# A change to a kernel

A Trainium2 kernel in Tile for eight cores. Each change is traced through the code before it is run; then its result is given, and at the end why.

## The inputs

From the reference program:

~~~python
D_MODEL = 1024
BATCH = 1
SEQ = 1024
DEPTH = 1
GMLP_WIDTH = D_MODEL
GMLP_GROUPS = 8
GMLP_GROUP_DIM = GMLP_WIDTH // GMLP_GROUPS
GMLP_CHUNK = 128
HGRN_HEADS = 8
HGRN_DK = 128
HGRN_DV = D_MODEL // HGRN_HEADS
HGRN_KEY_WIDTH = HGRN_HEADS * HGRN_DK
HGRN_VAL_WIDTH = HGRN_HEADS * HGRN_DV
HGRN_CHUNK = 64
HGRN_SCALE = HGRN_DK ** -0.5
N_BRANCHES = 2
D_FF = -(-(8 * D_MODEL) // (3 * 256)) * 256
IN_SIZES = (GMLP_WIDTH, GMLP_WIDTH, HGRN_KEY_WIDTH, HGRN_KEY_WIDTH,
            HGRN_VAL_WIDTH, HGRN_VAL_WIDTH, D_MODEL, D_MODEL)
IN_WIDTH = sum(IN_SIZES)
NORM_EPS = 1e-6
kernel_name = "gmlp_hgrn2_gated_hybrid_block"
_drawn_inputs = setup_float32
def setup_float32(seed: int = 0) -> dict:
    key = jax.random.key(0)
    ks = jax.random.split(key, 16)
    f32 = jnp.float32
    def normal(k, shape, scale):
        return jax.random.normal(k, shape, f32) * scale
    return {
        "x": normal(ks[0], (BATCH, SEQ, D_MODEL), 1.0),
        "norm_mix_g": 1.0 + normal(ks[1], (DEPTH, D_MODEL), 0.05),
        "w_in": normal(ks[2], (DEPTH, D_MODEL, IN_WIDTH), D_MODEL ** -0.5),
        "gmlp_ln_g": 1.0 + normal(ks[3], (DEPTH, GMLP_WIDTH), 0.05),
        "gmlp_ln_b": normal(ks[4], (DEPTH, GMLP_WIDTH), 0.02),
        "gmlp_w_s": normal(ks[5], (DEPTH, GMLP_GROUPS, GMLP_CHUNK, GMLP_CHUNK), GMLP_CHUNK ** -0.5),
        "gmlp_b_s": 1.0 + normal(ks[6], (DEPTH, GMLP_GROUPS, GMLP_CHUNK), 0.1),
        "hgrn_lb_table": normal(ks[7], (DEPTH + 1, HGRN_KEY_WIDTH), 0.5),
        "hgrn_norm_g": 1.0 + normal(ks[8], (DEPTH, HGRN_DV * HGRN_HEADS), 0.05),
        "w_branch_a": normal(ks[9], (DEPTH, GMLP_WIDTH, D_MODEL), GMLP_WIDTH ** -0.5),
        "w_branch_b": normal(ks[10], (DEPTH, HGRN_VAL_WIDTH, D_MODEL), HGRN_VAL_WIDTH ** -0.5),
        "w_out": normal(ks[11], (DEPTH, D_MODEL, D_MODEL), D_MODEL ** -0.5),
        "norm_ffn_g": 1.0 + normal(ks[12], (DEPTH, D_MODEL), 0.05),
        "w_gate_up": normal(ks[13], (DEPTH, D_MODEL, 2 * D_FF), D_MODEL ** -0.5),
        "w_down": normal(ks[14], (DEPTH, D_FF, D_MODEL), D_FF ** -0.5),
        "norm_final_g": 1.0 + normal(ks[15], (D_MODEL,), 0.05),
    }
def setup_float32(seed=0):
    import zlib
    import numpy as np
    out = dict(_drawn_inputs(seed))
    spreads = {}
    factors = {'gmlp_ln_g': 4.974,
     'gmlp_ln_b': 24.535,
     'hgrn_norm_g': 3.755,
     'gmlp_b_s': 2.959,
     'norm_ffn_g': 2.784}
    for name, (base, spread) in spreads.items():
        noise = np.random.default_rng([zlib.crc32(name.encode()), seed]).standard_normal(out[name].shape)
        drawn = base * np.exp(spread * noise) if base else spread * noise
        out[name] = __import__('jax').numpy.asarray(drawn.astype(out[name].dtype))
    for name, factor in factors.items():
        out[name] = (out[name] * factor).astype(out[name].dtype)
    return out
def setup_inputs():
    return {k: jnp.asarray(v).astype(jnp.bfloat16) for k, v in setup_float32(0).items()}
~~~

## The kernel

This version passes the check below. Parts that the changes do not touch are left out, as marked.

~~~python
import math
import concourse.bass as bass
import concourse.tile as tile
from concourse import mybir
from concourse.kernels.custom_comms.operand import get_peer_info
from concourse.libnrt import PhysicalAddress, logical_to_physical_core_id
F32 = mybir.dt.float32
BF16 = mybir.dt.bfloat16
ACTF = mybir.ActivationFunctionType
ALU = mybir.AluOpType
ALL = ("core_a", "core_b", "hbm")
EPS = 1e-6
S, D, P = 1024, 1024, 128
NT = S // P
KO = D // P
DFF = 2816
NB = 11
OWN_FIRST = 5
def rank_pa(arm, r):
    base = arm.logical - arm.logical % 8
    return PhysicalAddress.from_phys(logical_to_physical_core_id(base + r, arm.node_id_4), node_id=arm.node_id_4)
def input_shard_spec():
    return {
        "x": (None, ALL, None),
        "gmlp_ln_g": (None, ALL),
        "gmlp_ln_b": (None, ALL),
        "gmlp_w_s": (None, ALL, None, None),
        "gmlp_b_s": (None, ALL, None),
        "hgrn_lb_table": (None, ALL),
        "hgrn_norm_g": (None, ALL),
        "w_down": (None, None, ("core_b", "hbm")),
        "norm_final_g": (("core_b", "hbm"),),
    }
def kernel(tc, ins, outs):
# ... lines 35 to 43 left out
    def after(inst, on):
        tc.add_manual_dep(inst.ins, on.ins.name,
                          mybir.DependencyInfo(mybir.DependencyClass.Sync, mybir.DependencyReason.DATA),
                          reason="keep the DMA queues short around exchanges")
    from contextlib import ExitStack
    with ExitStack() as es:
# ... lines 50 to 53 left out
        def mm_ps(shape=(P, 512), dt=F32, name="mm"):
            return pmm.tile(list(shape), dt, name=name, tag="mm", bufs=4)
        def tp_ps(shape=(P, 1024), dt=BF16, name="tp"):
            return pmm.tile(list(shape), dt, name=name, tag="tp", bufs=2)
        def sm_ps(shape=(P, 512), dt=F32, name="sm"):
            return pmm.tile(list(shape), dt, name=name, tag="sm", bufs=2)
        def q8(shape, name):
            return big.tile(list(shape), BF16, name=name, tag="q8", bufs=6)
        wq = [q8((P, KO, 4, P), f"wq{h}") for h in range(2)]
        xTa = [q8((P, 4, 8 * P), f"xT{h}") for h in range(2)]
        XP = ((0, 1), (1, 1), (2, 1), (3, 1), (4, 2), (6, 2))
# ... lines 65 to 67 left out
        xT_mine = cst.tile([P, KO, P], BF16, name="xTm")
        st_mine = cst.tile([P, NT, 2], F32, name="st_mine")
        st_all = cst.tile([P, 8, NT, 2], F32, name="st_all")
        gt_mine = cst.tile([P, 8, 256], BF16, name="gt_mine")
        gt_all = cst.tile([P, 8, 256], BF16, name="gt_all")
        aT_mine = cst.tile([P, 8, P], BF16, name="aT_mine")
        aT_all = cst.tile([P, 8, P], BF16, name="aT_all")
        oT_mine = cst.tile([P, 8, P], BF16, name="oT_mine")
        oT_all = cst.tile([P, 8, P], BF16, name="oT_all")
        ET = mybir.EngineType
# ... lines 78 to 80 left out
        cc = es1.enter_context(
            tc.collective(
                replica_groups=[list(range(8))],
                shared_outs=[xTa[0][:], xTa[1][:], st_all[:], gt_all[:], aT_all[:], oT_all[:]],
                sems=4 + len(XP),
            )
# ... lines 87 to 89 left out
        PARTS = [3, 2, 0, 5, 1, 4, 6, 7]
        def wslot(slot):
            return wq[slot // 4][:, :, slot % 4, :]
        def load_w(slot, pid):
            return nc.sync.dma_start(
                out=wslot(slot),
                in_=w_in[:, :, PARTS[slot], bass.ds(pid, 1), :].rearrange("p ko o c -> p ko (o c)"),
            )
        vec = cst.tile([32, P], BF16, name="vec")
        nc.vector.memset(vec[:], 0.0)
        warm = cst.tile([P, 512], BF16, name="warm")
        nc.vector.memset(warm[:], 0.0)
        vecg = cst.tile([8, P], BF16, name="vecg")
        xown = cst.tile([P, D], BF16, name="xown")
        XC = 640
# ... lines 105 to 108 left out
        dum = cst.tile([P, 1], F32, name="dum")
        nc.scalar.activation(dum[:], warm[:, 0:1], ACTF.Sqrt)
        nc.sync.dma_start(out=vecg[:], in_=ins["norm_mix_g"].rearrange("o (k c) -> (o k) c", c=P))
        for arm in tc.SwitchCoreId([ET.SP]):
            for slot in (0, 1):
                load_w(slot, arm.logical % 8)
        pid = nc.sync.partition_id()
# ... lines 116 to 124 left out
        ident = cst.tile([P, P], BF16, name="ident")
# ... lines 126 to 128 left out
        mhalf = cst.tile([P, NT], F32, name="mhalf")
        nc.gpsimd.memset(mhalf[:], -0.5)
        wps_ = mm_ps()
        def keep_warm(n, cols=512):
            for _ in range(n):
                nc.tensor.matmul(wps_[:, 0:cols], lhsT=warm[:, 0:P], rhs=warm[:, 0:cols], start=True, stop=True)
        def rsqrt(out_t, ms):
            n = out_t.shape[1]
            nc.gpsimd.tensor_tensor(out=out_t[:], in0=ms, in1=mhalf[:, 0:n], op=ALU.pow)
# ... lines 138 to 140 left out
        g_mix = cst.tile([P, 8], F32, name="g_mix")
        ss = cst.tile([P, 2], F32, name="ss")
        sq = s1.tile([P, D], BF16, name="sq")
# ... lines 144 to 146 left out
        rx = cst.tile([P, 1], F32, name="rx")
# ... lines 148 to 151 left out
        xs = s1.tile([P, D], BF16, name="xs")
# ... lines 153 to 169 left out
        ones = cst.tile([P, P], BF16, name="ones")
        x_sent = nc.gpsimd.memset(ones[:], 1.0)
        for i in range(len(XP)):
            cc.wait_inc(s_x[i], incs[i], acquire=[xpc[i]])
        vps = tp_ps((P, 32), BF16)
        nc.tensor.transpose(vps[:], vec[:], ident[0:32, 0:32])
        vt = cst.tile([P, 32], F32, name="vt")
# ... lines 177 to 184 left out
        wsr = cst.tile([P, P], BF16, name="wsr")
        after(nc.sync.dma_start(out=wsr[:], in_=ins["gmlp_w_s"][0, 0]), x_sent)
        bsr = cst.tile([1, P], BF16, name="bsr")
        after(nc.sync.dma_start(out=bsr[:], in_=ins["gmlp_b_s"][0]), x_sent)
        lnb = cst.tile([P, P], BF16, name="lnb")
        after(nc.sync.dma_start(out=lnb[:], in_=ins["gmlp_ln_b"][0:1, :].to_broadcast([P, P])), x_sent)
        def load(out, in_, depth=3):
            d = nc.sync.dma_start(out=out, in_=in_)
            after(d, loads[-depth])
            loads.append(d)
            return d
        wa, wb, wo = [wts.tile([P, KO, D], BF16, name=nm) for nm in ("wa", "wb", "wo")]
        for t, src in ((wa, wa_d), (wb, wb_d), (wo, wo_d)):
            for h in range(8):
                load(t[:, h : h + 1, :], src[:, h : h + 1, :])
        fing = cst.tile([P, 256], BF16, name="fing")
        load(fing[:], ins["norm_final_g"].rearrange("(o d) -> o d", o=1).to_broadcast([P, 256]))
        gus = []
        def load_gu(j, on=None):
            n = 256 if j < 5 else 128
            t = q8((P, KO, 2, n), f"gu{j}")
            for kh in range(2):
                ks = slice(kh * 4, kh * 4 + 4)
                for tt in range(2):
                    d = load(t[:, ks, tt, :],
                             gu_d[:, ks, tt, bass.ds(par, 1), j * 256 : j * 256 + n].rearrange("p k m n -> p k (m n)"), 2 if j == 3 else 4 if j < 3 else 3)
                    if on is not None and kh == 0 and tt == 0:
                        after(d, on)
            gus.append(t)
        th = s1.tile([P, S], F32, name="th")
        uT = s1.tile([P, S], BF16, name="uT")
        gs = s1.tile([P, S], BF16, name="gs")
        vg = s1.tile([P, NT, P], BF16, name="vg")
        iv = s1.tile([P, NT, P], BF16, name="iv")
        bst = s1.tile([P, NT, 6], F32, name="bst")
        def proj_k(ps, slot, h, ks):
            for k in ks:
                nc.tensor.matmul(ps[:].rearrange("p (r c) -> p r c", r=4), lhsT=wslot(slot)[:, k, :],
                                 rhs=xk[k][:, 4 * h : 4 * h + 4, :],
                                 start=(k == 0), stop=(k == KO - 1))
        def projT(slot, h):
            ps = mm_ps()
            proj_k(ps, slot, h, range(KO))
            return ps
        def u_half(h):
            ps = projT(2, h)
            nc.scalar.activation(uT[:, h * 512 : h * 512 + 512], ps[:], ACTF.Gelu_apprx_tanh)
        def g_act(h):
            ps = projT(3, h)
            thg = s1.tile([P, 512], F32, name="thg", bufs=2)
            nc.scalar.activation(thg[:], ps[:], ACTF.Tanh, scale=0.5)
            return ps, thg
        def g_mul(h, ps, thg):
            nc.vector.scalar_tensor_tensor(out=gs[:, h * 512 : h * 512 + 512], in0=thg[:], scalar=1.0, in1=ps[:],
                                           op0=ALU.add, op1=ALU.mult)
        def rows(c2, s0):
            ps = mm_ps((P, 2, 256))
            for e in range(2):
                c = 2 * c2 + e
                for k in range(KO):
                    nc.tensor.matmul(ps[:, e, :], lhsT=xk[k][:, c, :],
                                     rhs=wq[1][:, k, s0 : s0 + 2, :],
                                     start=(k == 0), stop=(k == KO - 1))
            return ps
        def v_evac(c2, ps):
            nc.scalar.activation(vg[:, 2 * c2 : 2 * c2 + 2, :], ps[:, :, 0:128], ACTF.Gelu_apprx_tanh)
        def iv_evac(c2, ps):
            nc.vector.tensor_copy(out=iv[:, 2 * c2 : 2 * c2 + 2, :], in_=ps[:, :, 128:256])
        A = s1.tile([P, 16, 64], F32, name="A")
        Dm = s1.tile([P, 16, 64], F32, name="Dm")
        qin = s1.tile([P, S], BF16, name="qin")
        kin = s1.tile([P, S], BF16, name="kin")
        kT = s1.tile([P, NT, P], BF16, name="kT")
        def hgrn_decay(h, lf):
            c8 = slice(h * 8, h * 8 + 8)
            nc.vector.tensor_tensor_scan(out=A[:, c8, :].rearrange("p a b -> p (a b)"),
                                         data0=rst[:].rearrange("p a b -> p (a b)"),
                                         data1=lf[:], initial=0.0, op0=ALU.mult, op1=ALU.add)
            nc.vector.tensor_tensor(out=Dm[:, c8, :], in0=A[:, c8, :],
                                    in1=A[:, c8, 31:32].to_broadcast([P, 8, 64]), op=ALU.subtract)
        def k_half(h):
            kk = s1.tile([P, 512], F32, name="kk", bufs=2)
            nc.gpsimd.tensor_scalar(out=kk[:], in0=th[:, h * 512 : h * 512 + 512], scalar1=nc1[:], scalar2=c1[:],
                                    op0=ALU.mult, op1=ALU.add)
            return kk
        def hgrn_exp(h):
            dmf = Dm[:, h * 8 : h * 8 + 8, :].rearrange("p a b -> p (a b)")
            E2 = s1.tile([P, 512], F32, name="E2", bufs=2)
            nc.scalar.activation(E2[:], dmf, ACTF.Exp, scale=-1.0)
            E1 = s1.tile([P, 512], F32, name="E1", bufs=2)
            nc.scalar.activation(E1[:], dmf, ACTF.Exp, bias=lnsc[:])
            return E1, E2
        def kq_in(h, gates, q):
            sl = slice(h * 512, (h + 1) * 512)
            kk, (E1, E2) = gates
            nc.vector.tensor_tensor(out=kin[:, sl], in0=kk[:], in1=E2[:], op=ALU.mult)
            nc.vector.tensor_tensor(out=qin[:, sl], in0=q[:], in1=E1[:], op=ALU.mult)
        def f_act(h, ps):
            nc.scalar.activation(th[:, h * 512 : h * 512 + 512], ps[:], ACTF.Tanh, scale=0.5)
        def lf_act(h):
            lf = s1.tile([P, 512], F32, name="lf", bufs=2)
            nc.scalar.activation(lf[:], th[:, h * 512 : h * 512 + 512], ACTF.Ln, scale=c1[:], bias=c0[:])
            return lf
        def k_tr(h):
            tp = tp_ps((P, 4, P))
            for c in range(4):
                t0 = (h * 4 + c) * P
                nc.tensor.transpose(tp[:, c, :], kin[:, t0 : t0 + P], ident[:])
            return tp
        def k_ev(h, tp):
            nc.scalar.copy(out=kT[:, h * 4 : h * 4 + 4, :], in_=tp[:])
        def k_t(h):
            k_ev(h, k_tr(h))
        hg05 = cst.tile([P, 1], F32, name="hg05")
        nc.vector.tensor_scalar(out=hg05[:], in0=vt[:, 17:18], scalar1=0.5, scalar2=None, op0=ALU.mult)
        dl = cst.tile([P, 1], F32, name="dl")
        nc.vector.tensor_sub(out=dl[:], in0=vt[:, 18:19], in1=vt[:, 19:20])
        thl = cst.tile([P, 1], F32, name="thl")
        nc.scalar.activation(thl[:], dl[:], ACTF.Tanh, scale=0.5)
        lb = cst.tile([P, 1], F32, name="lb")
        nc.vector.tensor_scalar(out=lb[:], in0=thl[:], scalar1=0.5, scalar2=0.5, op0=ALU.mult, op1=ALU.add)
        c1 = cst.tile([P, 1], F32, name="c1")
        nc.vector.tensor_scalar(out=c1[:], in0=lb[:], scalar1=-0.5, scalar2=0.5, op0=ALU.mult, op1=ALU.add)
        c0 = cst.tile([P, 1], F32, name="c0")
        nc.vector.tensor_add(out=c0[:], in0=lb[:], in1=c1[:])
        nc1 = cst.tile([P, 1], F32, name="nc1")
        nc.vector.tensor_scalar(out=nc1[:], in0=c1[:], scalar1=-1.0, scalar2=None, op0=ALU.mult)
        epst = cst.tile([P, 1], F32, name="epst")
        nc.vector.memset(epst[:], EPS)
        lnsc = cst.tile([P, 1], F32, name="lnsc")
        nc.vector.memset(lnsc[:], -0.5 * math.log(128.0))
        rst = cst.tile([P, 8, 64], F32, name="rst")
        nc.vector.memset(rst[:], 1.0)
        nc.vector.memset(rst[:, :, 0:1], 0.0)
        scT = [cst.tile([P, 4, P], BF16, name=f"scT{h}") for h in range(2)]
        nc.vector.memset(scT[0][:], 0.0)
        nc.vector.memset(scT[1][:], 0.0)
        msk_f = cst.tile([P, P], F32, name="msk_f")
        nc.gpsimd.memset(msk_f[:], 1.0)
        nc.gpsimd.affine_select(out=msk_f[:], in_=msk_f[:], pattern=[[1, P]], compare_op=ALU.is_ge,
                                fill=0.0, base=0, channel_multiplier=-1)
        nc.gpsimd.memset(msk_f[0:64, 64:128], 0.0)
        msk = cst.tile([P, 4, P], mybir.dt.uint8, name="msk")
        for i in range(4):
            nc.gpsimd.tensor_copy(out=msk[:, i, :], in_=msk_f[:])
        keep_warm(4)
        f = [mm_ps() for _ in range(2)]
# ... lines 332 to 341 left out
        lf = [lf_act(h) for h in range(2)]
        nc.scalar.activation(dum[:], epst[:], ACTF.Exp)
        kk = [k_half(h) for h in range(2)]
        hgrn_decay(0, lf[0])
# ... lines 346 to 351 left out
        gexp = cst.tile([P, 16], F32, name="gexp")
        nc.vector.tensor_copy(out=gexp[:], in_=Dm[:, :, 63])
        nc.vector.tensor_add(out=gexp[:, 0:15], in0=gexp[:, 0:15], in1=A[:, 1:16, 31])
        gl = cst.tile([P, 16], F32, name="gl")
        nc.scalar.activation(gl[:], gexp[:], ACTF.Exp)
        vi.append(rows(2, 0))
        k_t(0)
# ... lines 359 to 367 left out
        wsT0 = cst.tile([P, P], BF16, name="wsT0")
        nc.vector.tensor_copy(out=wsT0[:], in_=wps[:])
        wsT = cst.tile([P, P], BF16, name="wsT")
        nc.gpsimd.affine_select(out=wsT[:], in_=wsT0[:], pattern=[[1, P]], compare_op=ALU.is_ge,
                                fill=0.0, base=0, channel_multiplier=-1)
        Us = [None] * 16
        state = [None]
        def p_mm(g):
            pp = [sm_ps((P, 4, P)) for _ in range(2)]
            for c in range(8 * g, min(8 * g + 8, 15)):
                b, r0 = c // 2, (c % 2) * 64
                nc.tensor.matmul(pp[c % 2][:, b % 4, :], lhsT=kT[r0 : r0 + 64, b, :], rhs=iv[r0 : r0 + 64, b, :],
                                 start=True, stop=True)
            return pp
        def chain(g, pp, between=()):
            between = list(between)
            for c in range(8 * g, min(8 * g + 8, 15)):
                pc = pp[c % 2][:, (c // 2) % 4, :]
                Vn = s1.tile([P, P], F32, name="V", bufs=4)
                if state[0] is None:
                    nc.vector.tensor_copy(out=Vn[:], in_=pc)
                else:
                    nc.vector.scalar_tensor_tensor(out=Vn[:], in0=state[0][:], scalar=gl[:, c - 1 : c],
                                                   in1=pc, op0=ALU.mult, op1=ALU.add)
                state[0] = Vn
                U = s1.tile([P, P], BF16, name="U", bufs=15)
                if c % 2 == 0 or c > 7:
                    nc.scalar.activation(U[:], Vn[:], ACTF.Copy, scale=gl[:, c : c + 1])
                else:
                    nc.gpsimd.tensor_scalar(out=U[:], in0=Vn[:], scalar1=gl[:, c : c + 1], scalar2=None, op0=ALU.mult)
                Us[c + 1] = U
                for _ in range(3 if c >= 12 else 0):
                    if between:
                        between.pop(0)()
        def scores(h):
            sc = mm_ps((P, 4, P))
            for c in range(4):
                t0 = (h * 4 + c) * P
                nc.tensor.matmul(sc[:, c, :], lhsT=kin[:, t0 : t0 + P], rhs=qin[:, t0 : t0 + P],
                                 start=True, stop=True)
            nc.vector.copy_predicated(out=scT[h][:], mask=msk[:], data=sc[:])
        def o_mm(h):
            ops = sm_ps((P, 4, P))
            for c in range(4):
                b = h * 4 + c
                nc.tensor.matmul(ops[:, c, :], lhsT=iv[:, b, :], rhs=scT[h][:, c, :], start=True, stop=False)
                for e in range(2):
                    ch = 2 * b + e
                    if ch == 0:
                        continue
                    nc.tensor.matmul(ops[:, c, e * 64 : e * 64 + 64], lhsT=Us[ch][:],
                                     rhs=qin[:, ch * 64 : ch * 64 + 64], start=False, stop=(e == 1))
            o2 = s1.tile([P, 512], BF16, name="o2", bufs=2)
            nc.scalar.activation(o2[:], ops[:].rearrange("p a b -> p (a b)"), ACTF.Square)
            return ops, o2
        p0 = p_mm(0)
# ... lines 424 to 433 left out
        for c in range(NT):
            nc.vector.bn_aggr(out=st_mine[:, c, :], in_=bst[:, c, :])
        inc = cc.remote_dma_broadcast_einops(
            st_all[:].rearrange("p r c s -> p r (c s)"), st_mine[:].rearrange("p c s -> p (c s)"),
            remote_sem=s_st, repeat="R p c -> S p R c")
        p1 = p_mm(1)
        scores(1)
        cc.wait_inc(s_st, inc, acquire=[st_all[:]])
        m2 = s1.tile([P, 8, NT], F32, name="m2")
        mu = s1.tile([P, NT], F32, name="mu")
        ex = s1.tile([P, NT], F32, name="ex")
        mm_ = s1.tile([P, NT], F32, name="mm_")
        var = s1.tile([P, NT], F32, name="var")
        rv = s1.tile([P, NT], F32, name="rv")
        stv = [
            lambda: nc.vector.tensor_tensor(out=m2[:], in0=st_all[:, :, :, 0], in1=st_all[:, :, :, 0], op=ALU.mult),
            lambda: nc.vector.reduce_sum(out=mu[:], in_=st_all[:, :, :, 0].rearrange("p r c -> p c r"),
                                         axis=mybir.AxisListType.X),
            lambda: nc.vector.tensor_tensor(out=m2[:], in0=m2[:], in1=st_all[:, :, :, 1], op=ALU.add),
            lambda: nc.vector.tensor_scalar(out=mu[:], in0=mu[:], scalar1=0.125, scalar2=None, op0=ALU.mult),
            lambda: nc.vector.reduce_sum(out=ex[:], in_=m2[:].rearrange("p r c -> p c r"), axis=mybir.AxisListType.X),
            lambda: nc.vector.tensor_mul(out=mm_[:], in0=mu[:], in1=mu[:]),
            lambda: nc.vector.scalar_tensor_tensor(out=var[:], in0=ex[:], scalar=0.125, in1=mm_[:], op0=ALU.mult,
                                                   op1=ALU.subtract),
            lambda: nc.vector.tensor_scalar(out=var[:], in0=var[:], scalar1=0.0, scalar2=EPS, op0=ALU.max, op1=ALU.add),
            lambda: rsqrt(rv, var[:]),
        ]
        chain(1, p1, stv)
        cps = tp_ps((P, P), F32)
        nc.tensor.matmul(cps[:], lhsT=lnb[:], rhs=wsT[:], start=True, stop=False)
        nc.tensor.matmul(cps[:], lhsT=ones[0:1, :], rhs=bsr[:], start=False, stop=True)
        Cc = cst.tile([P, 1, P], F32, name="Cc")
        nc.vector.tensor_copy(out=Cc[:, 0, :], in_=cps[:])
        g_mul(0, *g_act(0))
        g1 = g_act(1)
        def gate_half(t, h, ps=None):
            ps = ps or projT(6 + t, h)
            thgt = s1.tile([P, 4, P], F32, name="thgt", bufs=2)
            nc.scalar.activation(thgt[:].rearrange("p a b -> p (a b)"), ps[:], ACTF.Tanh, scale=0.5)
            return thgt
        def gate_out(t, h, thgt):
            return nc.vector.tensor_scalar(out=gt_mine[:, 4 * h : 4 * h + 4, t * P : (t + 1) * P], in0=thgt[:],
                                           scalar1=0.5, scalar2=0.5, op0=ALU.mult, op1=ALU.add)
        gate0 = gate_half(0, 0)
        vls = []
        for b in range(NT):
            vl = s1.tile([P, P], BF16, name="vl", bufs=8)
# ... lines 481 to 484 left out
        o1 = o_mm(1)
        nc.scalar.activation(dum[:], epst[:], ACTF.Ln)
        ps01 = mm_ps()
        for h in range(2):
            sl = slice(h * 512, (h + 1) * 512)
            mx = mm_ps((P, 4, P))
            proj_k(ps01, 6, 1, range(4 * h, 4 * h + 4))
            for c in range(4):
                b = h * 4 + c
                nc.tensor.matmul(mx[:, c, :], lhsT=vls[b][:], rhs=wsT[:], start=True, stop=True)
            t1 = s1.tile([P, 4, P], F32, name="t1", tag="kk", bufs=2)
            nc.vector.scalar_tensor_tensor(out=t1[:], in0=mx[:], scalar=ln_g, in1=Cc[:].to_broadcast([P, 4, P]),
                                           op0=ALU.mult, op1=ALU.add)
            a_done = nc.vector.tensor_tensor(out=aT_mine[:, h * 4 : h * 4 + 4, :],
                                             in0=t1[:], in1=uT[:, sl].rearrange("p (a b) -> p a b", a=4), op=ALU.mult)
        inc = cc.remote_dma_broadcast_einops(aT_all[:], aT_mine[:], remote_sem=s_a, rearrange="R p S c -> S p R c")
        cc.wait_inc(s_a, inc, acquire=[aT_all[:]])
        load_gu(0, a_done)
        g_mul(1, *g1)
        lts = []
        for h in range(2):
            ssb = tp_ps((P, 512), F32)
            nc.tensor.matmul(ssb[:], lhsT=ones[:], rhs=(o0, o1)[h][1][:], start=True, stop=True)
            lt = s1.tile([P, 512], F32, name="lt", tag="E1", bufs=2)
            nc.scalar.activation(lt[:], ssb[:], ACTF.Ln, scale=1.0 / P, bias=epst[:])
            lts.append(lt)
        for h in range(2):
            sl = slice(h * 512, (h + 1) * 512)
            rs = s1.tile([P, 512], F32, name="rs", tag="E2", bufs=2)
            nc.scalar.activation(rs[:], lts[h][:], ACTF.Exp, scale=-0.5)
            on = s1.tile([P, 512], F32, name="on", tag="lf", bufs=2)
            nc.vector.tensor_tensor(out=on[:], in0=(o0, o1)[h][0][:].rearrange("p a b -> p (a b)"), in1=rs[:], op=ALU.mult)
            nc.vector.scalar_tensor_tensor(out=oT_mine[:, h * 4 : h * 4 + 4, :].rearrange("p a b -> p (a b)"),
                                           in0=on[:], scalar=hg05[:], in1=gs[:, sl], op0=ALU.mult, op1=ALU.mult)
        inc = cc.remote_dma_broadcast_einops(oT_all[:], oT_mine[:], remote_sem=s_o, rearrange="R p S c -> S p R c")
        cc.wait_inc(s_o, inc, acquire=[oT_all[:]])
        gate_out(0, 0, gate0)
        for t, h in ((0, 1), (1, 0), (1, 1)):
            g_done = gate_out(t, h, gate_half(t, h, ps01 if (t, h) == (0, 1) else None))
        nc.scalar.activation(dum[:], epst[:], ACTF.Silu)
        inc = cc.remote_dma_broadcast_einops(gt_all[:], gt_mine[:], remote_sem=s_gt, rearrange="R p S c -> S p R c")
        cc.wait_inc(s_gt, inc, acquire=[gt_all[:]])
        es1.close()
        fp = es.enter_context(tc.sbuf_pool(name="fp", bufs=1, reuse_waits="tile"))
        dn = fp.tile([P, 2 * NB, 256], BF16, name="dn")
        load_gu(1, g_done)
# ... lines 531 to 534 left out
        hT2 = fp.tile([P, 2, KO, P], BF16, name="hT2")
        r2bc = fp.tile([P, 2, P], F32, name="r2bc")
        FB = ((0, 4), (4, 8), (8, NB))
        ffT = [[fp.tile([P, 2, b - a, 2, 2, 64], BF16, name=f"ffT{h}{a}") for a, b in FB] for h in range(2)]
        ffS = fp.tile([P, NB, 2, 2, 64], BF16, name="ffS")
        def ff_blk(j):
            h, j = divmod(j, NB)
            i = j // 4
            return ffT[h][i][:, :, j - FB[i][0]]
        xh = fp.tile([P, 2, 2, 2, 2, 64], BF16, name="xh")
        xr = fp.tile([P, 2, 2, 2, 2, 64], BF16, name="xr")
        def mask_n(arm, rank):
            return bin(get_peer_info(rank_pa(arm, rank), arm.pa).peer_dma_mask).count("1")
        arrivals = []
        def peer_send(moves, sem, got=None):
            due = None
            for arm in tc.SwitchCoreId([mybir.EngineType.Pool]):
                me = arm.logical % 8
                for x, o, i in moves(me):
                    inf = get_peer_info(arm.pa, rank_pa(arm, me ^ x))
                    cc.remote_dma(o, i, remote_sem=sem, pid=inf.peer_pid, routing_id=inf.peer_routing_id,
                                  dma_engine_mask=inf.peer_dma_mask)
                n = sum(mask_n(arm, me ^ x) for x, _, _ in moves(me))
                assert due in (None, n)
                due = n
            if got is None:
                cc.wait_inc(sem, due, acquire=[o for _, o, _ in moves(0)])
            else:
                arrivals.append(lambda: cc.wait_inc(sem, due, acquire=got))
        mT = fp.tile([P, KO, P], BF16, name="mT")
        x2b = fp.tile([P, KO, 2, 64], BF16, name="x2b")
        def branch(w, src, h):
            ps = mm_ps((P, 4, P))
            for c in range(4):
                o = (4 * h + c) * P
                for r in range(8):
                    nc.tensor.matmul(ps[:, c, :], lhsT=w[:, r, o : o + P], rhs=src[:, r, :],
                                     start=(r == 0), stop=(r == 7))
            return ps
        pas = [branch(wa, aT_all, h) for h in range(2)]
        pbs = [branch(wb, oT_all, h) for h in range(2)]
        y_all = wa[:].rearrange("p (f q) d -> p f q d", f=4)
        ss_all = fp.tile([P, 4, 2, 4, 2], F32, name="ss_all")
        nc.gpsimd.memset(ss_all[:], 0.0)
        cc = es.enter_context(tc.collective(
            replica_groups=[list(range(8))],
            shared_outs=[hT2[:], r2bc[:], *[t[:] for h in ffT for t in h], xr[:], wa[:], ss_all[:]], sems=13))
        s_h, s_r = cc.sems[0:2]
        s_ff = cc.sems[2:6]
        s_y = cc.sems[6:13]
        mas = []
        for h in range(2):
            ma = fp.tile([P, 4, P], F32, name="ma", bufs=2)
            nc.vector.tensor_tensor(out=ma[:], in0=pas[h][:], in1=gt_all[:, h * 4 : h * 4 + 4, 0:128], op=ALU.mult)
            mas.append(ma)
        pos = [sm_ps((P, 4, P)) for _ in range(2)]
        for h in range(2):
            mb = fp.tile([P, 4, P], F32, name="mb", bufs=2)
            nc.vector.tensor_tensor(out=mb[:], in0=pbs[h][:], in1=gt_all[:, h * 4 : h * 4 + 4, 128:256], op=ALU.mult)
            nc.vector.tensor_tensor(out=mT[:, h * 4 : h * 4 + 4, :], in0=mas[h][:], in1=mb[:], op=ALU.add)
        for kh in range(2):
            for c in range(8):
                o = pos[c // 4][:, c % 4, :]
                if kh == 0:
                    nc.tensor.matmul(o, lhsT=xown[:, c * P : (c + 1) * P], rhs=ident[:], start=(c % 4 == 0), stop=False)
                for k in range(kh * 4, kh * 4 + 4):
                    nc.tensor.matmul(o, lhsT=wo[:, k, c * P : (c + 1) * P], rhs=mT[:, k, :],
                                     start=False, stop=(k == 7 and c % 4 == 3))
        sqT = fp.tile([P, KO, P], BF16, name="sqT")
        for h in range(2):
            hs = slice(h * 4, h * 4 + 4)
            nc.vector.tensor_tensor(out=hT2[:, 0, hs, :], in0=pos[h][:],
                                    in1=g_ffn[:, hs].unsqueeze(2).to_broadcast([P, 4, P]), op=ALU.mult)
            nc.scalar.activation(sqT[:, hs, :], pos[h][:], ACTF.Square, scale=1.0 / 32.0)
            nc.scalar.copy(out=x2b[:, hs], in_=pos[h][:].rearrange("p c (t f) -> p c f t", f=2))
        peer_send(lambda me: [(1, hT2[:, 1], hT2[:, 0])], s_h)
        def gu_mm(ps, j, sides):
            w = gus[j // 2]
            o = (j % 2) * P
            for tt in range(2):
                for k in range(KO):
                    nc.tensor.matmul(ps[:, tt, sides, :], lhsT=w[:, k, tt, o : o + P], rhs=hT2[:, sides, k, :],
                                     start=(k == 0), stop=(k == KO - 1))
        def gu_evac(ps, j, sides):
            n = sides.stop - sides.start
            tg = fp.tile([P, 2, P], F32, name="tg", bufs=2)
            nc.vector.tensor_tensor(out=tg[:, 0:n], in0=ps[:, 0, sides, :], in1=r2bc[:, sides, :], op=ALU.mult)
            nc.scalar.activation(tg[:, 0:n], tg[:, 0:n], ACTF.Silu)
            tu = fp.tile([P, 2, P], F32, name="tu", bufs=2)
            nc.vector.tensor_tensor(out=tu[:, 0:n], in0=ps[:, 1, sides, :], in1=r2bc[:, sides, :], op=ALU.mult)
            done = nc.vector.tensor_tensor(out=ff_blk(j)[:, bass.ds(pair_v, 1), :, sides, :].rearrange("p o f s t -> p (o f) s t"), in0=tu[:, 0:n].rearrange("p s (t f) -> p f s t", f=2),
                                           in1=tg[:, 0:n].rearrange("p s (t f) -> p f s t", f=2), op=ALU.mult)
            for t in range(sides.start, sides.stop):
                nc.scalar.copy(out=ffS[:, j, :, 1 - t, :], in_=ff_blk(j)[:, bass.ds(pair_a, 1), :, t, :].rearrange("p o f t -> p (o f) t"))
            return done
        own, peer, both = slice(0, 1), slice(1, 2), slice(0, 2)
        early = [mm_ps((P, 2, 2, P)) for _ in range(4)] + [sm_ps((P, 2, 2, P))]
        def own_k(ks, js):
            for j in js:
                o = (j % 2) * P
                for tt in range(2):
                    for k in ks:
                        nc.tensor.matmul(early[j][:, tt, 0, :], lhsT=gus[j // 2][:, k, tt, o : o + P],
                                         rhs=hT2[:, 0, k, :], start=(k == 0 and tt == 0),
                                         stop=(k == KO - 1 and tt == 1))
        own_k(range(0, 4), range(OWN_FIRST))
        rs_ps = tp_ps((P, 1), F32)
        for k in range(KO):
            nc.tensor.matmul(rs_ps[:], lhsT=sqT[:, k, :], rhs=ones[:, 0:1], start=(k == 0), stop=(k == KO - 1))
        r2 = fp.tile([P, 1], F32, name="r2")
        nc.vector.tensor_scalar(out=r2[:], in0=rs_ps[:], scalar1=EPS, scalar2=None, op0=ALU.add)
        nc.gpsimd.tensor_tensor(out=r2[:], in0=r2[:], in1=mhalf[:, 0:1], op=ALU.pow)
        r2h = fp.tile([P, 1], BF16, name="r2h")
        nc.vector.tensor_copy(out=r2h[:], in_=r2[:])
        r2l = fp.tile([P, 1], F32, name="r2l")
        nc.vector.tensor_tensor(out=r2l[:], in0=r2[:], in1=r2h[:], op=ALU.subtract)
        diag = fp.tile([P, 2, P], BF16, name="diag")
# ... lines 652 to 655 left out
        for i in range(2):
            nc.tensor.matmul(rps[:], lhsT=ones[:], rhs=diag[:, i, :], start=(i == 0), stop=(i == 1))
        nc.scalar.copy(out=r2bc[:, 0, :], in_=rps[:])
        peer_send(lambda me: [(1, r2bc[:, 1], r2bc[:, 0])], s_r)
        nc.sync.dma_start(out=xr[:, bass.ds((pid >> 1) & 1, 1), 0].rearrange("p o c f t -> p (o c) f t"), in_=x2b[:, bass.ds(quarter * 2, 2)])
        own_k(range(4, 8), range(3, OWN_FIRST))
        gu_evac(early[0], 0, own)
# ... lines 663 to 666 left out
        for m in range(2):
            for j, n in ((0, 4), (4, 4), (8, 3)):
                d = load(dn[:, m * NB + j : m * NB + j + n, :],
                         dn_d[:, bass.ds(1 - par if m else par, 1), j : j + n, :].rearrange("p m j n -> p (m j) n"), 3)
                if m + j == 0:
                    after(d, own_done)
        def xr_moves(me):
            return [(x, xr[:, (me >> 1) & 1, x & 1], x2b[:, 2 * ((me ^ x) & 3) : 2 * ((me ^ x) & 3) + 2])
                    for x in (1, 2, 3)]
        peer_send(xr_moves, s_ff[3], [xr[:]])
        def ff_send(i):
            a, b = FB[i]
            def moves(me):
                own = (me >> 1) & 1
                return [(1, ffT[1][i][:, own], ffS[:, a:b]), (2, ffT[0][i][:, own], ffT[0][i][:, own]),
                        (3, ffT[1][i][:, own], ffS[:, a:b])]
            peer_send(moves, s_ff[i], [ffT[0][i][:], ffT[1][i][:]])
        for j in range(NB):
            ps = early[j] if j < OWN_FIRST else mm_ps((P, 2, 2, P))
            gu_mm(ps, j, peer if j < OWN_FIRST else both)
            gu_evac(ps, j, peer if j < OWN_FIRST else both)
            for i, (_, e) in enumerate(FB):
                if j == e - 1:
                    ff_send(i)
                    if i == 1:
                        arrivals[0]()
                        for b2 in range(2):
                            for side in range(2):
                                nc.gpsimd.tensor_copy(out=xh[:, :, b2, :, side, :], in_=xr[:, b2, side])
        for got in arrivals[1:]:
            got()
        nc.scalar.activation(dum[:], epst[:], ACTF.Sqrt)
        ym = fp.tile([P, 4, 256], BF16, name="ym")
        def down(f, acc, c, n, js):
            for i in range(n // P if js[0] == 0 else 0):
                nc.tensor.matmul(acc[:, i * P : i * P + P], lhsT=xh[:, c // P + i, f // 2, f % 2].rearrange("p s t -> p (s t)"),
                                 rhs=ident[:], start=(i == 0), stop=False)
            for j in js:
                nc.tensor.matmul(acc[:, 0:n], lhsT=ff_blk(j)[:, f // 2, f % 2].rearrange("p s t -> p (s t)"),
                                 rhs=dn[:, j, c : c + n], start=False, stop=(j == 2 * NB - 1))
            return acc
        def gain(f, acc, c, n):
            nc.vector.tensor_tensor(out=ym[:, f, c : c + n], in0=acc[:, 0:n], in1=fing[:, c : c + n], op=ALU.mult)
        def sum_sq(acc, n, out_):
            sq = fp.tile([P, 256], BF16, name="sq2", bufs=2)
            nc.scalar.activation(sq[:, 0:n], acc[:, 0:n], ACTF.Square, scale=1.0 / 32.0, accum_out=out_)
        def parts(p):
            if p % 2 == 0:
                return [(slice(0, 128), slice(0, 128))]
            return [(slice(64, 128), slice(0, 64)), (slice(0, 64), slice(64, 128))]
        LAST = 3
        def sem_y(f, q, sums):
            return s_y[f if f < LAST else (LAST + q if sums else LAST + 2 + q)]
        def to_rank0(f, order):
            for arm in tc.SwitchCoreId([mybir.EngineType.Pool]):
                me = arm.logical % 8
                q, p = me // 4, me % 4
                if me != 0:
                    inf = get_peer_info(arm.pa, rank_pa(arm, 0))
                    for piece in order:
                        for d, o in parts(p):
                            if piece is None:
                                mv = ss_all[d, f, q, p], ss_all[o, f, 0, 0]
                            else:
                                c0, c1 = piece
                                mv = y_all[d, f, q, 256 * p + c0 : 256 * p + c1], ym[o, f, c0:c1]
                            cc.remote_dma(mv[0], mv[1], remote_sem=sem_y(f, q, piece is None), pid=inf.peer_pid,
                                          routing_id=inf.peer_routing_id, dma_engine_mask=inf.peer_dma_mask)
        def at_rank0(f):
            for arm in tc.SwitchCoreId([mybir.EngineType.Pool]):
                if arm.logical % 8 == 0:
                    def count(lo, hi, n):
                        return n * sum(len(parts(r % 4)) * mask_n(arm, r) for r in range(lo, hi))
                    if f < LAST:
                        cc.wait_inc(s_y[f], count(1, 8, 2), acquire=[y_all[:, f], ss_all[:, f]])
                    else:
                        for q, (lo, hi) in enumerate(((1, 4), (4, 8))):
                            cc.wait_inc(sem_y(f, q, True), count(lo, hi, 1), acquire=[ss_all[:, f, q]])
                        for q, (lo, hi) in enumerate(((1, 4), (4, 8))):
                            cc.wait_inc(sem_y(f, q, False), count(lo, hi, 2), acquire=[y_all[:, f, q]])
        def rms(f, lo, hi):
            t = fp.tile([P, 2], F32, name="rms", bufs=4)
            nc.vector.tensor_reduce(out=t[:, 0 : hi - lo], in_=ss_all[:, f, lo:hi].rearrange("p q c i -> p q (c i)"),
                                    op=ALU.add, axis=mybir.AxisListType.X)
            nc.scalar.activation(t[:, 0 : hi - lo], t[:, 0 : hi - lo], ACTF.Sqrt, bias=epst[:])
            return t[:, 0 : hi - lo]
        def inv(t):
            nc.vector.reciprocal(out=t, in_=t)
        def scale(f, q, by):
            cuts = [(0, 256), (256, 512), (512, 1024)] if q == 0 else [(0, 512), (512, 1024)]
            for c0, c1 in cuts:
                src = ym[:, f, c0:c1] if q == 0 and c0 == 0 else y_all[:, f, q, c0:c1]
                if (f, q, c0) == (LAST, 0, 0):
                    nc.scalar.activation(y_all[:, f, q, c0:c1], src, ACTF.Copy, scale=by)
                else:
                    nc.vector.tensor_scalar(out=y_all[:, f, q, c0:c1], in0=src, scalar1=by, scalar2=None, op0=ALU.mult)
        def own_ss(f, i):
            return ss_all[:, f, 0, 0, i : i + 1]
        LEVEL = [[h * NB + j for h in range(2) for j in range(a, b)] for a, b in FB]
        jobs = [(0, tp_ps((P, 512), F32), 0, 256), (1, tp_ps((P, 512), F32), 0, 256), (2, sm_ps(), 0, 256),
                (3, sm_ps(), 0, 128), (3, mm_ps(), 128, 128)]
        for job in jobs:
            down(*job, LEVEL[0])
        def finish(f):
            t = rms(f, 0, 2)
            inv(t)
            scale(f, 0, t[:, 0:1])
            scale(f, 1, t[:, 1:2])
        for part in (jobs[0:2], jobs[2:3], jobs[3:4], jobs[4:5]):
            for job in part:
                down(*job, LEVEL[1])
            for f, acc, c, n in part:
                down(f, acc, c, n, LEVEL[2])
                sum_sq(acc, n, own_ss(f, 0 if c == 0 else 1))
                gain(f, acc, c, n)
                if f < LAST:
                    to_rank0(f, ((0, 256), None))
                    at_rank0(f)
        for f in range(LAST):
            finish(f)
        to_rank0(LAST, ((0, 128), None, (128, 256)))
        at_rank0(LAST)
        rs = [rms(LAST, q, q + 1) for q in range(2)]
        for q in range(2):
            inv(rs[q])
            scale(LAST, q, rs[q])
        ov = out[0].rearrange("(q b p f) d -> q b f p d", q=2, b=2, f=2)
        with tc.manual_schedule(engines={ET.SP}):
            for arm in tc.SwitchCoreId([ET.SP]):
                if arm.logical % 8 == 0:
                    for f in range(4):
                        for q in range(2):
                            for c in ((slice(0, 512), slice(512, 1024)) if f == LAST else (slice(0, 1024),)):
                                nc.sync.dma_start(out=ov[q, f // 2, f % 2][:, c], in_=y_all[:, f, q, c])
~~~

## The check

Each version is built for the chip and then run in the instruction-level simulator with its race detector on. The run must end, and the outputs must be finite and agree with the reference within bounds. A version can fail by a data race, a semaphore race, a deadlock, NaN or inf, wrong values, a read of memory that it has not written, or a refusal by the build. The simulator fills memory that was never written with NaN and refuses most reads of bytes that still belong to an earlier tile. Tile gives a tile its slot at its first write; tiles of one tag take their slots in the order in which the code first writes them, while other ready work may be reordered; a deadlock over slots is found when the kernel is built.

## Change 1, to the kernel above

~~~diff
--- before.py
+++ after.py
@@ -573,12 +573,13 @@
             return ps
         pas = [branch(wa, aT_all, h) for h in range(2)]
         pbs = [branch(wb, oT_all, h) for h in range(2)]
-        y_all = wa[:].rearrange("p (f q) d -> p f q d", f=4)
-        ss_all = fp.tile([P, 4, 2, 4, 2], F32, name="ss_all")
-        nc.gpsimd.memset(ss_all[:], 0.0)
+        y_out = wa[:].rearrange("p (f q) d -> p f q d", f=4)
+        yr = fp.tile([P, 4, 2, 4, 130], F32, name="yr")
+        yb = yr[:].rearrange("p f q c n -> p (f q c n)").bitcast(BF16).rearrange("p (f q c n) -> p f q c n", f=4, q=2, c=4)
+        nc.gpsimd.memset(yr[:, :, :, :, 128:130], 0.0)
         cc = es.enter_context(tc.collective(
             replica_groups=[list(range(8))],
-            shared_outs=[hT2[:], r2bc[:], *[t[:] for h in ffT for t in h], xr[:], wa[:], ss_all[:]], sems=13))
+            shared_outs=[hT2[:], r2bc[:], *[t[:] for h in ffT for t in h], xr[:], yr[:]], sems=13))
         s_h, s_r = cc.sems[0:2]
         s_ff = cc.sems[2:6]
         s_y = cc.sems[6:13]
@@ -696,7 +697,6 @@
         for got in arrivals[1:]:
             got()
         nc.scalar.activation(dum[:], epst[:], ACTF.Sqrt)
-        ym = fp.tile([P, 4, 256], BF16, name="ym")
         def down(f, acc, c, n, js):
             for i in range(n // P if js[0] == 0 else 0):
                 nc.tensor.matmul(acc[:, i * P : i * P + P], lhsT=xh[:, c // P + i, f // 2, f % 2].rearrange("p s t -> p (s t)"),
@@ -706,7 +706,7 @@
                                  rhs=dn[:, j, c : c + n], start=False, stop=(j == 2 * NB - 1))
             return acc
         def gain(f, acc, c, n):
-            nc.vector.tensor_tensor(out=ym[:, f, c : c + n], in0=acc[:, 0:n], in1=fing[:, c : c + n], op=ALU.mult)
+            nc.vector.tensor_tensor(out=yb[:, f, 0, 0, c : c + n], in0=acc[:, 0:n], in1=fing[:, c : c + n], op=ALU.mult)
         def sum_sq(acc, n, out_):
             sq = fp.tile([P, 256], BF16, name="sq2", bufs=2)
             nc.scalar.activation(sq[:, 0:n], acc[:, 0:n], ACTF.Square, scale=1.0 / 32.0, accum_out=out_)
@@ -715,63 +715,61 @@
                 return [(slice(0, 128), slice(0, 128))]
             return [(slice(64, 128), slice(0, 64)), (slice(0, 64), slice(64, 128))]
         LAST = 3
-        def sem_y(f, q, sums):
-            return s_y[f if f < LAST else (LAST + q if sums else LAST + 2 + q)]
-        def to_rank0(f, order):
+        def sem_y(f, q):
+            return s_y[f if f < LAST else LAST + q]
+        def to_rank0(f, pieces):
             for arm in tc.SwitchCoreId([mybir.EngineType.Pool]):
                 me = arm.logical % 8
                 q, p = me // 4, me % 4
                 if me != 0:
                     inf = get_peer_info(arm.pa, rank_pa(arm, 0))
-                    for piece in order:
+                    for c0, c1 in pieces:
                         for d, o in parts(p):
-                            if piece is None:
-                                mv = ss_all[d, f, q, p], ss_all[o, f, 0, 0]
-                            else:
-                                c0, c1 = piece
-                                mv = y_all[d, f, q, 256 * p + c0 : 256 * p + c1], ym[o, f, c0:c1]
-                            cc.remote_dma(mv[0], mv[1], remote_sem=sem_y(f, q, piece is None), pid=inf.peer_pid,
-                                          routing_id=inf.peer_routing_id, dma_engine_mask=inf.peer_dma_mask)
-        def at_rank0(f):
+                            cc.remote_dma(yr[d, f, q, p, c0:c1], yr[o, f, 0, 0, c0:c1], remote_sem=sem_y(f, q),
+                                          pid=inf.peer_pid, routing_id=inf.peer_routing_id,
+                                          dma_engine_mask=inf.peer_dma_mask)
+        def at_rank0(f, n):
             for arm in tc.SwitchCoreId([mybir.EngineType.Pool]):
                 if arm.logical % 8 == 0:
-                    def count(lo, hi, n):
+                    def count(lo, hi):
                         return n * sum(len(parts(r % 4)) * mask_n(arm, r) for r in range(lo, hi))
                     if f < LAST:
-                        cc.wait_inc(s_y[f], count(1, 8, 2), acquire=[y_all[:, f], ss_all[:, f]])
+                        cc.wait_inc(s_y[f], count(1, 8), acquire=[yr[:, f]])
                     else:
                         for q, (lo, hi) in enumerate(((1, 4), (4, 8))):
-                            cc.wait_inc(sem_y(f, q, True), count(lo, hi, 1), acquire=[ss_all[:, f, q]])
-                        for q, (lo, hi) in enumerate(((1, 4), (4, 8))):
-                            cc.wait_inc(sem_y(f, q, False), count(lo, hi, 2), acquire=[y_all[:, f, q]])
+                            cc.wait_inc(sem_y(f, q), count(lo, hi), acquire=[yr[:, f, q]])
+        rstd = [fp.tile([P, 2], F32, name=f"rstd{f}") for f in range(4)]
         def rms(f, lo, hi):
-            t = fp.tile([P, 2], F32, name="rms", bufs=4)
-            nc.vector.tensor_reduce(out=t[:, 0 : hi - lo], in_=ss_all[:, f, lo:hi].rearrange("p q c i -> p q (c i)"),
-                                    op=ALU.add, axis=mybir.AxisListType.X)
-            nc.scalar.activation(t[:, 0 : hi - lo], t[:, 0 : hi - lo], ACTF.Sqrt, bias=epst[:])
-            return t[:, 0 : hi - lo]
-        def inv(t):
+            t = rstd[f][:, lo:hi]
+            nc.vector.tensor_reduce(out=t, in_=yr[:, f, lo:hi, :, 128:130], op=ALU.add, axis=mybir.AxisListType.XY)
+            nc.scalar.activation(t, t, ACTF.Sqrt, bias=epst[:])
             nc.vector.reciprocal(out=t, in_=t)
-        def scale(f, q, by):
-            cuts = [(0, 256), (256, 512), (512, 1024)] if q == 0 else [(0, 512), (512, 1024)]
-            for c0, c1 in cuts:
-                src = ym[:, f, c0:c1] if q == 0 and c0 == 0 else y_all[:, f, q, c0:c1]
-                if (f, q, c0) == (LAST, 0, 0):
-                    nc.scalar.activation(y_all[:, f, q, c0:c1], src, ACTF.Copy, scale=by)
+        def scale(f, q):
+            by = rstd[f][:, q : q + 1]
+            for h in range(2):
+                o = y_out[:, f, q, h * 512 : h * 512 + 512].rearrange("p (c n) -> p c n", c=2)
+                i = yb[:, f, q, 2 * h : 2 * h + 2, 0:256]
+                if h == 1 and q == 1:
+                    nc.scalar.activation(o, i, ACTF.Copy, scale=by)
                 else:
-                    nc.vector.tensor_scalar(out=y_all[:, f, q, c0:c1], in0=src, scalar1=by, scalar2=None, op0=ALU.mult)
+                    nc.vector.tensor_scalar(out=o, in0=i, scalar1=by, scalar2=None, op0=ALU.mult)
+        def finish(fs):
+            for arm in tc.SwitchCoreId([ET.DVE, ET.Activation]):
+                if arm.logical % 8 == 0:
+                    for f in fs:
+                        if f < LAST:
+                            rms(f, 0, 2)
+                        for q in range(2):
+                            if f == LAST:
+                                rms(f, q, q + 1)
+                            scale(f, q)
         def own_ss(f, i):
-            return ss_all[:, f, 0, 0, i : i + 1]
+            return yr[:, f, 0, 0, 128 + i : 129 + i]
         LEVEL = [[h * NB + j for h in range(2) for j in range(a, b)] for a, b in FB]
         jobs = [(0, tp_ps((P, 512), F32), 0, 256), (1, tp_ps((P, 512), F32), 0, 256), (2, sm_ps(), 0, 256),
                 (3, sm_ps(), 0, 128), (3, mm_ps(), 128, 128)]
         for job in jobs:
             down(*job, LEVEL[0])
-        def finish(f):
-            t = rms(f, 0, 2)
-            inv(t)
-            scale(f, 0, t[:, 0:1])
-            scale(f, 1, t[:, 1:2])
         for part in (jobs[0:2], jobs[2:3], jobs[3:4], jobs[4:5]):
             for job in part:
                 down(*job, LEVEL[1])
@@ -780,21 +778,18 @@
                 sum_sq(acc, n, own_ss(f, 0 if c == 0 else 1))
                 gain(f, acc, c, n)
                 if f < LAST:
-                    to_rank0(f, ((0, 256), None))
-                    at_rank0(f)
-        for f in range(LAST):
-            finish(f)
-        to_rank0(LAST, ((0, 128), None, (128, 256)))
-        at_rank0(LAST)
-        rs = [rms(LAST, q, q + 1) for q in range(2)]
-        for q in range(2):
-            inv(rs[q])
-            scale(LAST, q, rs[q])
+                    to_rank0(f, ((0, 130),))
+                    at_rank0(f, 1)
+                if f == 2:
+                    finish([0])
+        to_rank0(LAST, ((0, 64), (64, 130)))
+        at_rank0(LAST, 2)
+        finish([1, 2, 3])
         ov = out[0].rearrange("(q b p f) d -> q b f p d", q=2, b=2, f=2)
         with tc.manual_schedule(engines={ET.SP}):
             for arm in tc.SwitchCoreId([ET.SP]):
                 if arm.logical % 8 == 0:
                     for f in range(4):
                         for q in range(2):
-                            for c in ((slice(0, 512), slice(512, 1024)) if f == LAST else (slice(0, 1024),)):
-                                nc.sync.dma_start(out=ov[q, f // 2, f % 2][:, c], in_=y_all[:, f, q, c])
+                            for c in ((slice(0, 512), slice(512, 1024)) if (f, q) == (LAST, 0) else (slice(0, 1024),)):
+                                nc.sync.dma_start(out=ov[q, f // 2, f % 2][:, c], in_=y_out[:, f, q, c])
~~~

### Trace

1. The hunks, in order.
   - Hunk 1: `y_all` becomes `y_out`, still a view of `wa`. `ss_all` is replaced by `yr` ([P,4,2,4,130] F32), with a BF16 view `yb`. A memset covers columns 128:130 only, and `shared_outs` lists `yr` in place of `wa` and `ss_all`.
   - Hunk 2: `ym` is removed.
   - Hunk 3: `gain` writes `yb[:, f, 0, 0, ...]`.
   - Hunk 4: `sem_y`, `to_rank0`, `at_rank0`, `rms` and `scale` are rewritten. Tiles `rstd0..3` replace `rms` with bufs=4, `finish` sits in a DVE/Activation switch, and `own_ss` points into `yr`.
   - Hunk 5: `finish([0])` is called after f=2, LAST uses two pieces, and the final DMAs read `y_out` with one split.

2. Layout of `yr`. One slot has 130 F32, which is 260 BF16. `yb[..., 0:256]` covers F32 columns 0 to 127, and the sums sit at 128 and 129. For f=0, `gain` writes BF16 0:256 and `own_ss(0,0)` writes column 128. Column 129 keeps the zero of `nc.gpsimd.memset(yr[:, :, :, :, 128:130], 0.0)`. For f=3, the jobs at c=0 and c=128 write BF16 0:128 and 128:256, and sums 128 and 129. All 130 columns are therefore written before a send, which closes the question of unwritten bytes.

3. The pieces. For f<3, `((0, 130),)` sends the whole slot. For f=3, (0,64) is BF16 0:128 and (64,130) is BF16 128:256 plus both sums. Source and destination are both F32, so there is no cast and BF16 pairs move as bytes. Rank 1 has q=0, p=1 and `parts(1)` gives two halves with partitions swapped; rank 4 has q=1, p=0; rank 7 has q=1, p=3. Only rank 0 owns slot (0,0) at rank 0, so no remote write meets its own result.

4. Semaphores. For f<3, each rank 1..7 sends `len(parts)` DMAs, each counted by its mask, and the wait is `count(1, 8)` with n=1: equal. For f=3 there are two pieces and n=2, split by q into `s_y[3]` (ranks 1..3) and `s_y[4]` (ranks 4..7): equal. `s_y[5:7]` go unused. Sums and data share one semaphore, but its wait asks for the full total of both, so a partial arrival cannot meet it.

5. Could a remote write meet rank 0's memset? The memset is issued before `tc.collective(... yr[:])`, in the place where the `ss_all` memset stood, and peers send only through that collective, after the `hT2` and `ff` exchanges. Those exchanges reach rank 0 only from ranks 1, 2 and 3 directly, so the order for ranks 4..7 rests on the entry of the collective, whose code is not printed. No printed line shows a new hole.

6. Operands of the reduction. `rms(f, 0, 2)` reads [P,2,4,2] and reduces XY to `rstd[f][:, 0:2]`; for LAST, [P,1,4,2] goes to [P,1]. Output and accumulation are F32. Sqrt with `epst` and the reciprocal follow on the same slice. These are SBUF operands on ACT and DVE and are legal.

7. `scale`: for h=0, `o` is y_out 0:512 seen as [P,2,256], and `i` is slots 0 and 1, BF16 0:256. For h=1, it is 512:1024 and slots 2 and 3. The shapes match and all four ranks of a half are covered. `y_out` overwrites `wa`, whose last readers are the `branch(wa, ...)` matmuls. Their PSUM result feeds everything that leads to `yr`, and Tile also tracks the tile.

8. Does rank 0 hang in `finish([0])`? DVE and ACT enter it before the f=3 `sum_sq` and `gain`, and it needs `at_rank0(0, 1)` on Pool. That needs peers' f=0 sends. Peers skip the arm because `arm.logical % 8 == 0` is false, and no peer waits on rank 0 after the `arrivals`. The chain has no cycle. The output DMAs then read `y_out`, whose writers in the arms Tile tracks; the SP queue's order does not matter to that.

9. Space, since `yr` is large: 4·2·4·130·4 = 16640 B per partition. It replaces `ss_all` (256), `ym` (2048) and the `rms` buffers (128 padded), and `rstd` adds 128. Net growth is 14336 B. Does it fit?
   - `big`: tag q8 has 6 × 8·4·128·2 = 49152.
   - `wts`: 3 × 16384 = 49152.
   - `fp`: dn 11264, hT2 4096, r2bc 1024, ffT 22528, ffS 5632, xh, xr, mT, x2b and sqT 5 × 2048 = 10240, ma and mb 8192, tg and tu 4096, diag 512, sq2 1024, yr 16640, r2, r2h and r2l 96, rstd 128. Sum 85472.

10. `cst`, printed tiles only, small ones padded to 32 B.
   - xTm 2048, st_mine 64, st_all 512, gt pair 8192, aT and oT pairs 8192: 19008.
   - vec 256, warm 1024, vecg 256, xown 2048: 22592.
   - dum, mhalf, g_mix, ss, rx 160, ident 256, ones 256, vt 128: 23392.
   - wsr, bsr, lnb 768, fing 512, nine scalars 288: 24960.
   - rst 2048, scT 2048, msk_f 512, msk 512: 30080.
   - gexp and gl 128, wsT0 and wsT 512, Cc 512: 31232.

11. Total: 49152 + 49152 + 85472 + 31232 = 215008 B. The Trainium skill's SBUF page gives 224 KiB active less 16 KiB of DMA-descriptor scratch on trn2, about 208 KiB usable, which is 212992 B. The printed tiles alone exceed that by 2016 B. Without padding of the small tiles the excess shrinks by only some 600 B. Before the change the same sum is 200672 B, which fits.

12. Can the pools avoid living together? `fp` opens after `es1.close()`, so `s1` (about 65 KiB) is already out of the sum. `wa`, `wb`, `wo`, the q8 tiles `gus`, and from `cst` `gt_all`, `aT_all`, `oT_all`, `xown`, `ident`, `ones` and `fing` are all used after that point, so `big`, `wts` and `cst` stay open. The pool openings (lines 50 to 53) are left out, so the exact reservation is not shown; other omitted tiles can only add. The remaining doubt is whether the full 16 KiB scratch is withheld here: at 224 KiB (229376 B) the kernel would fit.

13. Weighing. Protocol, counts, layout and reductions close on printed lines. The riskiest new accesses, the remote writes into `yr`, are covered by `cc.wait_inc(s_y[f], count(1, 8), acquire=[yr[:, f]])` for f<3 and by the waits on `sem_y(f, q)` for f=3. What stays open is the 16640 B of `yr`, which takes the printed total about 2 KiB past the usable SBUF. That would be met first, at the build and on every schedule. The forecast is a refusal for lack of space, with a real chance of a pass if the limit is looser.

Verdict before the run: the build refuses it (chance of passing: 42 in 100).

### Result

The version was refused by the build.

~~~text
ValueError: Not enough space for pool "fp" with 83.46875 kb per partition, max_allocated=0 in MemoryType.SB. There was 81.34375 kb per partition left
Pool allocated at kernel.py:609
~~~

## Trying a fix

Steps 9 to 11 found it: 83.46875 kb is step 9's 85472 B for "fp", against 81.34375 kb left, 83296 B. The 16640 B of `yr` leave "fp" 2176 B short. `tg` and `tu` can reuse the slots of `ma` and `mb`, which are dead after `mT`.

~~~diff
--- before.py
+++ after.py
@@ -619,8 +619,8 @@
         def gu_evac(ps, j, sides):
             n = sides.stop - sides.start
-            tg = fp.tile([P, 2, P], F32, name="tg", bufs=2)
+            tg = fp.tile([P, 2, P], F32, name="tg", tag="ma", bufs=2)
             nc.vector.tensor_tensor(out=tg[:, 0:n], in0=ps[:, 0, sides, :], in1=r2bc[:, sides, :], op=ALU.mult)
             nc.scalar.activation(tg[:, 0:n], tg[:, 0:n], ACTF.Silu)
-            tu = fp.tile([P, 2, P], F32, name="tu", bufs=2)
+            tu = fp.tile([P, 2, P], F32, name="tu", tag="mb", bufs=2)
             nc.vector.tensor_tensor(out=tu[:, 0:n], in0=ps[:, 1, sides, :], in1=r2bc[:, sides, :], op=ALU.mult)
             done = nc.vector.tensor_tensor(out=ff_blk(j)[:, bass.ds(pair_v, 1), :, sides, :].rearrange("p o f s t -> p (o f) s t"), in0=tu[:, 0:n].rearrange("p s (t f) -> p f s t", f=2),
~~~

Two 1024 B buffers each of `tg` and `tu` vanish, 4096 B in all. "fp" becomes 81376 B, 1920 B below the limit. Every `ma` and `mb` is read into `mT` before the first `gu_evac`, so the new waits close no cycle. What remains is a second fault in the rewritten tail that the refusal hid, such as an ordering fault in the DVE and Activation arms; its printed counts and layout agree. Chance of passing: 77 in 100.

The patched version passed the check.

The run confirms that `fp` fits and that the rest of change 1 passes the check; the patched version was not run on a chip. The patch cures the overflow and keeps `yr` whole. It gives up no overlap: `tg` and `tu` already depend on `mT` through `pos` and `hT2`, after the last reads of `ma` and `mb`. Sharing one pair alone saves 2048 B, less than the shortfall. No other printed place needs mending.

## Why change 1 failed

The rule that decides comes from the message: a pool must fit in what the open pools leave. The space left agrees with the 208 KiB of usable SBUF on the Trainium skill's SBUF page once the printed tiles of `big`, `wts` and `cst` are taken off. Before the change `fp` needed 71136 B, so 12160 B stood free; the net growth of 14336 B is more than that.

On a chip. The build refuses this version, so no program exists and nothing reaches a chip.

The trace in hindsight. The forecast was right. Steps 9 to 11 decided it. The printed excess of 2016 B is 160 B under the reported shortfall.

Step 8 is false in "it needs `at_rank0(0, 1)` on Pool": that `cc.wait_inc` executes nothing there, and rank 0's later accesses to `yr[:, f]` wait. Step 11's "some 600 B" recounts to 514 B: 80 and 252 in `cst`, 86 and 96 in `fp`.

Step 12 rested on left-out pool openings, and its doubt about the 16 KiB scratch is likely settled, since the space left matches 208 KiB. The refusal did not test steps 2 to 8; the pass of the patched version agrees with the protocol, counts and layout that they trace.

To carry over. When a change adds or enlarges tiles in a pool, add up the whole pool in bytes against the usable SBUF left by the pools still open: here 14336 B of growth missed by 2176 B.
